# A change to a kernel

A Trainium2 kernel in raw Bass for eight cores. Each change is traced through the code before it is run; then its result is given, and at the end why.

## The inputs

From the reference program:

~~~python
D_MODEL = 1024
BATCH = 4
SEQ = 8192
DEPTH = 2
NORM_EPS = 1e-5
N_EVEN = (DEPTH + 1) // 2
N_ODD = DEPTH // 2
POOL_WINDOWS = (2, 4, 8, 16)
N_POOL_GROUPS = len(POOL_WINDOWS)
POOL_WIDTH = D_MODEL
POOL_GC = POOL_WIDTH // N_POOL_GROUPS
CONV_WIDTH = D_MODEL
CONV_K = 3
EVEN_WIDTH = POOL_WIDTH + CONV_WIDTH
EVEN_IN = POOL_WIDTH + 3 * CONV_WIDTH + EVEN_WIDTH
HEAD_DIM = 64
N_HEADS = D_MODEL // HEAD_DIM
N_KV_HEADS = 2
GROUP = N_HEADS // N_KV_HEADS
ATTN_WIDTH = N_HEADS * HEAD_DIM
KV_WIDTH = N_KV_HEADS * HEAD_DIM
ODD_IN = ATTN_WIDTH + 2 * KV_WIDTH + ATTN_WIDTH
WINDOW = 128
Q_BLOCK = 128
ROPE_THETA = 500000.0
ROT_DIMS = HEAD_DIM // 4
def setup_inputs(seed: int = 0) -> dict:
    key = jax.random.key(seed)
    ks = jax.random.split(key, 16)
    nrm = jax.random.normal
    f32 = jnp.float32
    x = nrm(ks[0], (BATCH, SEQ, D_MODEL), f32)
    positions = jnp.broadcast_to(jnp.arange(SEQ, dtype=jnp.int32), (BATCH, SEQ))
    norm_g = 1.0 + 0.02 * nrm(ks[1], (DEPTH, D_MODEL), f32)
    w_in_even = nrm(ks[2], (N_EVEN, D_MODEL, EVEN_IN), f32) * D_MODEL ** -0.5
    w_pool = nrm(ks[3], (N_EVEN, N_POOL_GROUPS, POOL_GC, POOL_GC), f32) * POOL_GC ** -0.5
    pool_scale = 1.0 + 0.02 * nrm(ks[4], (N_EVEN, POOL_WIDTH), f32)
    conv_w = nrm(ks[5], (N_EVEN, CONV_K, CONV_WIDTH), f32) * CONV_K ** -0.5
    w_out_even = nrm(ks[6], (N_EVEN, EVEN_WIDTH, D_MODEL), f32) * EVEN_WIDTH ** -0.5
    w_in_odd = nrm(ks[7], (N_ODD, D_MODEL, ODD_IN), f32) * D_MODEL ** -0.5
    b_in_odd = 0.02 * nrm(ks[8], (N_ODD, ODD_IN), f32)
    attn_sinks = nrm(ks[9], (N_ODD, N_HEADS), f32)
    w_out_odd = nrm(ks[10], (N_ODD, ATTN_WIDTH, D_MODEL), f32) * ATTN_WIDTH ** -0.5
    b_out_odd = 0.02 * nrm(ks[11], (N_ODD, D_MODEL), f32)
    final_norm_g = 1.0 + 0.02 * nrm(ks[12], (D_MODEL,), f32)
    return {"x": x, "positions": positions, "norm_g": norm_g,
            "w_in_even": w_in_even, "w_pool": w_pool, "pool_scale": pool_scale,
            "conv_w": conv_w, "w_out_even": w_out_even,
            "w_in_odd": w_in_odd, "b_in_odd": b_in_odd, "attn_sinks": attn_sinks,
            "w_out_odd": w_out_odd, "b_out_odd": b_out_odd,
            "final_norm_g": final_norm_g}
~~~

## The kernel

This version passes the check below. Parts that the changes do not touch are left out, as marked.

~~~python
from contextlib import ExitStack
import numpy as np
import concourse.bass as bass
import concourse.mybir as mybir
from concourse.bass_utils import run_bass_kernel_spmd
F32 = mybir.dt.float32
BF16 = mybir.dt.bfloat16
I32 = mybir.dt.int32
AF = mybir.ActivationFunctionType
ALU = mybir.AluOpType
AX = mybir.AxisListType
NCORES = 8
DM = 1024
TOK = 4096
HALO = 128
HIST = 16
TL = HALO + TOK
EPS = 1e-5
NEG = -1.0e9
TWO_PI = 6.283185307179586
C1 = 6.28125
C2 = TWO_PI - C1
PI_SAFE = 3.1415925
HALF_PI = 1.5707963267948966
TILE_BLOCKS = [list(range(4 * i, 4 * i + 4)) for i in range(7)] + [[28], [29, 30, 31, 32]]
NT0 = len(TILE_BLOCKS)
NB0 = 33
UNITS = [("B", j) for j in range(8)] + [("A", c) for c in range(8)]
KC_ORDER = list(range(8, 16)) + list(range(8))
NT1 = 8
NB1 = 32
C_G = 0
C_PS = 16
C_CW = 24
C_BK = 48
C_BQ = 49
C_BZ = 57
C_INVF = 65
C_NEG = 66
C_MHALF = 67
C_KV = 68
NCST = 70
R_BOUT = 0
R_FG = 1024
NROW = 2048
V_BV = 0
V_NSINK = 128
NVEC = 144
W1_K, W1_V, W1_Q, W1_Z, W1_O = 0, 1, 2, 10, 18
class Signal:
    def __init__(self, step=1):
        self.step = step
        self.at = {}
        self.sem = None
        self.n = 0
    def bind(self, sem):
        self.sem = sem
        self.n = 0
    def inc(self, key):
        self.n += self.step
        self.at[key] = self.n
        return self.sem, self.step
    def of(self, key):
        return self.sem, self.at.get(key, 1)
COMPUTE = (
    "mm",
    "sq", "ybf", "foldS", "uhist", "hhist", "ucp", "silz", "hcp", "v0s", "silg", "tsin", "kcp", "kad", "qcp", "zs", "pexp",
    "es", "fsq", "fsc",
    "ident", "ropd", "foldV", "whist", "chist", "yTd", "y1d", "scan", "pcor", "pool", "abig", "cu", "v1", "v2",
    "gz", "resid", "init1", "neg", "cmb", "mx", "nm", "den", "rcp", "nrm", "gate", "finV", "rt", "vd",
    "idf", "mtri", "rs0", "rs", "uhead", "utail", "wtail", "chead", "ctail", "bmul", "ka", "kb", "kr", "kcy", "qad",
    "dm", "pu", "pl", "fin",
)
DMAS = (
    ["cstd", "pcd", "vecd", "fgd", "posd", "xh"] + ["hb%d" % i for i in range(4)] + ["tb%d" % i for i in range(3)] + ["x%d" % i for i in range(8)]
    + ["wl%d" % i for i in range(15)] + ["hs%d" % i for i in range(8)] + ["ys%d" % i for i in range(2)]
    + ["yl%d" % i for i in range(8)] + ["nt%d" % i for i in range(2)] + ["tq%d" % i for i in range(2)] + ["tk%d" % i for i in range(2)]
    + ["qd%d" % i for i in range(8)] + ["qr%d" % i for i in range(3)]
    + ["xk%d" % i for i in range(2)] + ["pT%d" % i for i in range(2)]
)
def layer0_steps():
    steps = []
    first = TILE_BLOCKS[0]
    for pair in (first[:2], first[2:], ["h"]):
        for what in ("n0s", "n0y", "n0T"):
            steps += [(what, 0, b) for b in pair]
    late = []
    for i, blocks in enumerate(TILE_BLOCKS):
        nxt = TILE_BLOCKS[i + 1] if i + 1 < NT0 else []
        for k in range(len(UNITS)):
            steps.append(("unit", i, k))
            if late:
                steps += late.pop(0)
            if k == 9:
                steps += [("n0s", i + 1, b) for b in nxt[:2]]
            if k == 11:
                steps += [("n0y", i + 1, b) for b in nxt[:2]]
        rest = nxt[2:]
        steps += [("n0T", i + 1, b) for b in nxt[:2]]
        steps += [("n0s", i + 1, b) for b in rest]
        if not nxt:
            for st, b in enumerate(blocks):
                steps.append(("op", i, b))
                if st >= 1:
                    steps.append(("n1s", i, blocks[st - 1]))
                if st >= 2:
                    steps.append(("n1T", i, blocks[st - 2]))
                if st >= 1:
                    steps.append(("n1y", i, blocks[st - 1]))
            steps += [("n1s", i, blocks[-1]), ("n1T", i, blocks[-2]), ("n1y", i, blocks[-1]), ("n1T", i, blocks[-1])]
            break
        if len(blocks) == 4:
            steps.append(("op", i, blocks[0]))
            for r in rest:
                steps += [("n0y", i + 1, r), ("n0t", i + 1, r)]
            steps += [("op", i, blocks[1]), ("n1s", i, blocks[0]), ("op", i, blocks[2])]
            steps += [("n0g", i + 1, r) for r in rest]
            steps += [("n1s", i, blocks[1]), ("op", i, blocks[3])]
        else:
            steps += [("op", i, blocks[0]), ("n1s", i, blocks[0])]
            for r in rest:
                steps += [("n0y", i + 1, r), ("n0T", i + 1, r)]
        steps += [("n1y", i, blocks[0]), ("n1t", i, blocks[0])]
        late = [[] for _ in range(len(blocks) + 1)]
        for st, b in enumerate(blocks):
            if st >= 1:
                late[st - 1] += [("n1y", i, b), ("n1t", i, b)]
            if st >= 2:
                late[st - 2].append(("n1s", i, b))
            late[st + 1] = [("n1g", i, b), ("n1w", i, b)] + late[st + 1]
    return steps
def layer1_tensor_order():
    order = [("k", -1, 0), ("v", -1, 0)] + [("q", 0, j) for j in range(4)] + [("k", 0, 0)]
    order += [("q", 0, j) for j in range(4, 8)] + [("v", 0, 0)] + [("z", 0, c) for c in range(4)]
    def fills(n):
        t = n // 4 + 1
        if n % 2:
            t, c = ((n + 1) // 4, 0) if n % 4 == 3 else (n // 4, 4)
            steps = [("z", t, c + k) for k in range(4)]
        else:
            steps = [("v", t, 0)] if n % 4 else [("k", t, 0)]
            steps += [("q", t, 2 * (n % 4) + j) for j in range(4)]
        return steps if t < NT1 else []
    for n in range(NB1 + 1):
        b, c, d = n - 1, n - 2, n - 3
        fill = fills(n)
        if n % 2:
            period = [("sv", n, 0), ("pt", b, 0), ("op", d, 1), ("sv", n, 1), ("fill", 0, 0), ("pt", b, 1), ("fill", 0, 0),
                      ("fa", c, 0), ("fill", 0, 0), ("fill", 0, 0), ("sv", n, 2), ("op", c, 0), ("sv", n, 3)]
            period += fills(n + 1)[:1]
        else:
            period = [("sv", n, 0), ("pt", b, 0), ("op", d, 1), ("sv", n, 1), ("fill", 0, 0), ("fill", 0, 0), ("fa", c, 0),
                      ("sv", n, 2), ("pt", b, 1), ("fill", 0, 0), ("sv", n, 3), ("op", c, 0), ("fill", 0, 0)]
            if n == 0:
                period.insert(0, ("fill", 0, 0))
            else:
                fill = fill[1:]
            if n == NB1:
                period = [("sv", n, 0), ("pt", b, 0), ("op", d, 1), ("sv", n, 1), ("fa", c, 0), ("sv", n, 2), ("pt", b, 1),
                          ("sv", n, 3), ("sv", n + 1, 0), ("op", c, 0), ("sv", n + 1, 1), ("op", c, 1), ("fa", b, 0),
                          ("op", b, 0), ("op", b, 1)]
        for what, m, j in period:
            if what == "fill":
                order += [fill.pop(0)] if fill else []
            elif what in ("sv", "k", "v", "q", "z") or 0 <= m < NB1:
                order.append((what, m, j))
    return order
def values_of(n, j):
    m, y = (n - 2, j + 2) if j < 2 else (n - 1, j - 2)
    return (m, y) if 0 <= m < NB1 else None
STEP_US = {"sv": 0.75, "pt": 0.0, "fa": 0.5, "op": 1.95, "k": 1.75, "q": 1.75, "z": 1.75, "v": 1.85}
AFTER = {
    "k": [("ACT", "kc", 0.1), ("SP", "kx", 0.8), ("POOL", "kr", 5.0), ("ACT", "kd", 15.0), ("SP", "tk", 15.0)],
    "q": [("DVE", "rt", 0.1), ("ACT", "qc", 0.1), ("POOL", "qa", 1.7), ("SP", "qd", 1.5), ("SP", "tq", 3.0)],
    "v": [("DVE", "vd", 0.1)],
    "z": [("ACT", "zs", 0.1)],
    "sv": [("DVE", "sv", 0.1), ("ACT", "ex", 2.9), ("POOL", "dm", 2.6)],
    "pt": [("POOL", "pl", 0.1)],
    "fa": [("DVE", "ga", 0.1)],
    "op": [("DVE", "rs", 0.1), ("ACT", "fs", 1.2), ("POOL", "fr", 3.2), ("ACT", "fn", 8.0), ("POOL", "ff", 9.5),
           ("SP", "st", 12.5), ("SP", "hl", 15.5)],
}
def layer1_orders():
    orders = {"ACT": [], "DVE": [], "POOL": [], "SP": []}
    now = 0.0
    late = {}
    for no, (what, i, j) in enumerate(layer1_tensor_order()):
        if what == "sv":
            two = (i, j - 2) if j >= 2 else (i - 1, j + 2)
            if two in late and late[two][0] > now:
                orders["ACT"].append((now, -1, ("ex",) + two))
            elif two in late:
                orders["ACT"].append(late[two] + (("ex",) + two,))
        if what == "sv" and j == 0 and i < NB1:
            if i % 4 == 1:
                orders["POOL"].append((now, no, ("kcy", i // 4, 0)))
            if i % 4 == 2:
                orders["SP"].append((now, no, ("yl", i // 4 + 2, 0)))
            if i == 0:
                orders["POOL"].append((now, no, ("fg", 0, 0)))
                orders["SP"].append((now, no, ("hl", -1, 0)))
        now += STEP_US[what]
        if what == "sv" and j == 0 and 1 <= i <= NB1:
            orders["ACT"].append((now + 3.0, no, ("es", i - 1, 0)))
        if what == "sv" and j == 1:
            table = now + 3.0
        for eng, name, lag in AFTER[what]:
            if i == NB1 - 1 and name in ("fn", "ff"):
                if name == "ff" and j:
                    orders["DVE"].append((now + lag, no, ("ff", i, j)))
                continue
            if j == 0 and name in ("fs", "fr", "fn", "ff", "st", "hl"):
                continue
            if name == "dm" and (j != 3 or i >= NB1):
                continue
            if name == "ex":
                if i < NB1:
                    late[(i, j)] = (now + lag, no)
                    if j % 2:
                        orders["SP"].append((now + lag + 1.3, no, ("pt", i, j // 2)))
                continue
            if name == "rt" and j >= 2 or name == "qc" and j < 2 or name in ("qa", "tq") and j != 1 or name == "qd" and j == 0:
                continue
            when = now + (min(lag, 6.0) if i < 0 else lag)
            if name == "zs" and (i, j // 4) != (0, 0):
                when = max(when, table)
            orders[eng].append((when, no, (name, i, j)))
    return {eng: [step for _, _, step in sorted(steps)] for eng, steps in orders.items()}
def build():
    sig = {name: Signal() for name in COMPUTE}
    sig.update({name: Signal(16) for name in DMAS})
    bank_of = {}
    write_program(sig, bank_of)
    return write_program(sig, bank_of)
def custom_ap(ap, dims):
    return type(ap)(tensor=ap.tensor, offset=ap.offset, ap=dims)
def write_program(sig, bank_of):
    nc = bass.Bass("TRN2", target_bir_lowering=False)
    stack = ExitStack()
    for name, s in sig.items():
        s.bind(stack.enter_context(nc.semaphore("s_" + name)))
    mm = sig["mm"]
    def din(name, shape, dt=F32):
        return nc.dram_tensor(name, shape, dt, kind="ExternalInput").ap()
# ... lines 245 to 257 left out
    out_d = nc.dram_tensor("out", [TOK, DM], F32, kind="ExternalOutput").ap()
    h1_d = nc.dram_tensor("h1d", [TOK, DM], F32, kind="Internal").ap()
    y1_d = nc.dram_tensor("y1d", [NB0, 128, 1024], BF16, kind="Internal").ap()
    q_d = nc.dram_tensor("qd", [2, 128, 8, 512], BF16, kind="Internal").ap()
    tab_d = nc.dram_tensor("tabd", [24, TL], F32, kind="Internal").ap()
    def sbuf(where, name, shape, dt):
        return where.enter_context(nc.sbuf_tensor(name, shape, dt))
    cst = sbuf(stack, "cstt", [128, NCST], F32)
    identb = sbuf(stack, "identb", [128, 128], BF16)
    msk = sbuf(stack, "msk", [128, 128], F32)
    ss = sbuf(stack, "ss", [128, 2, NB0 + 1], F32)
    rstd = sbuf(stack, "rstd", [128, 2, NB0 + 1], F32)
    fss = sbuf(stack, "fss", [128, 32], F32)
    frs = sbuf(stack, "frs", [128, 32], F32)
# ... lines 272 to 279 left out
    SU = [sbuf(a0, "SU%d" % i, [128, 528], F32) for i in range(2)]
    SW = [sbuf(a0, "SW%d" % i, [128, 512], F32) for i in range(2)]
    SZ = [sbuf(a0, "SZ%d" % i, [128, 512], F32) for i in range(2)]
# ... lines 283 to 299 left out
    XP = sbuf(a1, "XP", [32, 512], F32)
# ... lines 301 to 305 left out
    P = sbuf(a1, "P", [128, 2, 2, 8, 128], BF16)
    PF = sbuf(a1, "PF", [128, 2, 8, 128], BF16)
    PU = sbuf(a1, "PU", [128, 2, 8, 128], BF16)
    PL = sbuf(a1, "PL", [128, 2, 8, 128], BF16)
# ... lines 310 to 317 left out
    ps = stack.enter_context(nc.psum_tensor("ps", [128, 8, 512], F32))
    def col(i):
        return cst[:, i:i + 1]
    def we_chunk(kind, idx, part):
        if kind == "B":
            return we[:, 4 * idx + part, :]
        return we[:, 32 + 8 * part + idx, :]
    def nblk(i):
        return len(TILE_BLOCKS[i])
    l0 = layer0_steps()
    l1 = layer1_orders()
    yslot = {}
    yprev = {}
    order = [(s[0][1], s[2]) for s in l0 if s[0] in ("n0y", "n1y")]
    squares = [(s[0][1], s[2]) for s in l0 if s[0] in ("n0s", "n1s")]
    by_dma = {(s[0][1], s[2]) for s in l0 if s[0] in ("n0t", "n1t")}
    for no, who in enumerate(order):
        yslot[who] = no % 2
        yprev[who] = order[no - 2] if no >= 2 else None
    hslot = {b: b % 8 for b in range(NB0)}
    hslot["h"] = 7
    def ncol(b):
        return NB0 if b == "h" else b
    def transposed(who):
        return sig["nt%d" % yslot[who]].of(who) if who in by_dma else mm.of(("nT",) + who)
    def unit_no(i, k):
        return i * len(UNITS) + k
    def unit_free(i, k):
        no = unit_no(i, k) - 2
        if no < 0:
            return []
        j, kk = divmod(no, len(UNITS))
        if UNITS[kk][0] == "B":
            return [("bmul", (j, kk)), ("ctail", (j, kk))]
        return [("abig", (j, kk)), ("utail", (j, kk)), ("wtail", (j, kk))]
    LAST0 = NT0 - 1
    last_unit = (LAST0, len(UNITS) - 1)
    block = stack.enter_context(nc.Block())
    def layer0_done(e):
        for b in range(25, 33):
            e.wait_ge(*sig["hs%d" % (b % 8)].of(b))
        e.wait_ge(*sig["ys1"].of(31))
        e.wait_ge(*sig["ys0"].of(32))
        e.wait_ge(*sig["ybf"].of(("1", 32)))
        e.wait_ge(*sig["bmul"].of((LAST0, 7)))
        e.wait_ge(*sig["abig"].of(last_unit))
        e.wait_ge(*sig["wtail"].of(last_unit))
    def table_rows(lo, rows, t0, n):
        return tab_d[lo:lo + rows, t0:t0 + n]
    @block.sync
    def _(e):
        e.dma_start(out=cst[:], in_=cst_d).then_inc(*sig["cstd"].inc(0))
        e.dma_start(out=SU[0][:, 0:264].bitcast(I32), in_=pos16).then_inc(*sig["posd"].inc(0))
        def load_x(b):
            if b != "h" and b >= 8:
                e.wait_ge(*sig["ybf"].of(("1", b - 8)))
                if b > 8:
                    e.wait_ge(*sig["hs%d" % (b % 8)].of(b - 8))
            if b == 7:
                e.wait_ge(*sig["ybf"].of(("0", "h")))
            e.dma_start(out=h[:, hslot[b], :], in_=x_ext[HIST + 128 * b:HIST + 128 * b + 128, :]).then_inc(
                *sig["x%d" % hslot[b]].inc(b))
        def tables_q(i):
            if i:
                e.wait_ge(*sig["rt"].of((i - 1, 1)))
            for g, lo in enumerate((0, 16)):
                src = table_rows(lo, 8, 128 + 512 * i, 512)
                e.dma_start(out=tq[:, g, :], in_=custom_ap(src, [[0, 16], [TL, 8], [1, 512]])).then_inc(
                    *sig["tq%d" % g].inc(i))
        def tables_k(i):
            t0, n = (0, 128) if i < 0 else (128 + 512 * i, 512)
            if i >= 0:
                e.wait_ge(*sig["kb"].of(i - 1))
            src = custom_ap(table_rows(0, 8, t0, n), [[0, 4], [TL, 8], [1, n]])
            e.dma_start(out=tk[:, 0, 0:n], in_=src).then_inc(*sig["tk0"].inc(i))
            for x in range(2):
                src = custom_ap(table_rows(8 + 8 * x, 8, t0, n), [[0, 2], [TL, 8], [1, n]])
                e.dma_start(out=tk[16 * x:16 * x + 16, 1, 0:n], in_=src).then_inc(*sig["tk1"].inc((i, x)))
        for b in TILE_BLOCKS[0]:
            load_x(b)
        e.dma_start(out=h[0:16, 7, :], in_=x_ext[0:16, :]).then_inc(*sig["xh"].inc(0))
        e.dma_start(out=pcorr[:], in_=pcorr_d).then_inc(*sig["pcd"].inc(0))
        for what, i, b in l0:
            if what == "unit" and b == 3 and i + 1 < NT0:
                if i == 0:
                    e.wait_ge(*mm.of(("gb", 0, 3)))
                for nb in TILE_BLOCKS[i + 1]:
                    load_x(nb)
            if what == "n1y" and b >= 1:
                e.wait_ge(*sig["resid"].of((0, b, 1)))
                e.dma_start(out=h1_d[128 * (b - 1):128 * b, :], in_=h[:, hslot[b], :]).then_inc(
                    *sig["hs%d" % hslot[b]].inc(b))
            if what in ("n0t", "n1t"):
                who = (what[1], b)
                e.wait_ge(*sig["ybf"].of(who))
                if what == "n0t":
                    e.wait_ge(*mm.of(("z", i - 1, len(UNITS) - 1)))
                    dst = yT[:, TILE_BLOCKS[i].index(b), :, :]
                else:
                    e.wait_ge(*(sig["ys%d" % (b % 2)].of(b - 2) if b >= 2 else mm.of(("fold", 3, 3))))
                    dst = y1s[:, b % 2, :].rearrange("p (k t) -> p k t", k=8)
                e.dma_start(out=dst, in_=ybuf[:, yslot[who], :], transpose=True).then_inc(*sig["nt%d" % yslot[who]].inc(who))
            if what in ("n1T", "n1w"):
                e.wait_ge(*sig["y1d"].of(b))
                e.dma_start(out=y1_d[b], in_=y1s[:, b % 2, :]).then_inc(*sig["ys%d" % (b % 2)].inc(b))
            if (what, i, b) == ("unit",) + last_unit:
# ... lines 424 to 427 left out
                for g in range(3):
                    e.wait_ge(*sig["tb%d" % g].of(0))
                tables_k(-1)
                tables_q(0)
                e.dma_start(out=vec[:], in_=vec_d).then_inc(*sig["vecd"].inc(0))
                for st in range(4):
                    e.wait_ge(*sig["ys%d" % ((1 + st) % 2)].of(1 + st))
                    e.dma_start(out=yL[:, 0, st, :, :].rearrange("p k t -> p (k t)"), in_=y1_d[1 + st]).then_inc(
                        *sig["yl%d" % st].inc(st))
        def load_yL(i):
            for st in range(4):
                b = 4 * i + st
                e.wait_ge(*sig["ys%d" % ((1 + b) % 2)].of(1 + b))
                e.dma_start(out=yL[:, i % 2, st, :, :].rearrange("p k t -> p (k t)"), in_=y1_d[1 + b]).then_inc(
                    *sig["yl%d" % (4 * (i % 2) + st)].inc(b))
        def load_h(n):
            if n >= 5:
                e.wait_ge(*sig["hs%d" % (n % 5)].of(("out", n - 5)))
            e.wait_ge(*sig["hb%d" % ((n + 1) % 4)].of(n + 1))
            e.dma_start(out=h1[:, n % 5, :], in_=h1_d[128 * n:128 * n + 128, :]).then_inc(*sig["x%d" % (n % 5)].inc(("1", n)))
        for what, i, j in l1["SP"]:
            if what == "tq" and i + 1 < NT1:
                tables_q(i + 1)
            if what == "tk" and i + 1 < NT1:
                tables_k(i + 1)
            if what == "yl" and i < NT1:
                e.wait_ge(*mm.of(("zl", i - 2, 7)))
                load_yL(i)
            if what == "hl":
                if i < 0:
                    layer0_done(e)
                    for n in range(5):
                        load_h(n)
                elif i + 5 < NB1:
                    load_h(i + 5)
            if what == "kx":
                n = 128 if i < 0 else 512
# ... lines 465 to 504 left out
    def _(e):
        emptied = {}
        count = [0]
        def claim(banks, key, *ends):
            for b in banks:
                for name, k in emptied.get(b, ()):
                    e.wait_ge(*sig[name].of(k))
            for b in banks:
                emptied[b] = ends
            bank_of[key] = banks[0]
            return banks[0]
        def ring():
            b = count[0] % 6
            count[0] += 1
            return [b]
        def proj(key, w, src, n, ends):
            b = claim(ring(), key, *ends)
            wk = w.rearrange("p (k n) -> p k n", k=8)
            for kc in range(8):
                r = e.matmul(out=ps[:, b, 0:n], lhsT=wk[:, kc, :], rhs=src(kc), start=kc == 0, stop=kc == 7)
            r.then_inc(*mm.inc(key))
        def transposes(key, ends, src, banks):
            b = claim(banks, key, *ends)
            p = ps[:, b, :].bitcast(BF16)
            for kc in range(8):
                r = e.transpose(out=p[:, kc * 128:(kc + 1) * 128], in_=src[:, kc * 128:(kc + 1) * 128], identity=identb[:])
            r.then_inc(*mm.inc(key))
        e.wait_ge(*sig["ident"].of(0))
        for what, i, b in l0:
            if what == "n0T" and b == "h":
                e.wait_ge(*sig["ybf"].of(("0", "h")))
                bk = claim(ring(), ("nT", "0", "h"), ("yTd", "h"))
# ... lines 537 to 540 left out
                r.then_inc(*mm.inc(("nT", "0", "h")))
            elif what in ("n0T", "n1T"):
                ly = what[1]
                e.wait_ge(*sig["ybf"].of((ly, b)))
                transposes(("nT", ly, b), [("yTd" if ly == "0" else "y1d", b)], ybuf[:, yslot[(ly, b)], :], ring())
            if what == "unit":
# ... lines 547 to 553 left out
                if i == 0:
# ... lines 555 to 577 left out
                    bk = claim(ring(), ("hist",) + u, ("chist" if kind == "B" else "uhist", u))
                    for o, (_, part) in enumerate(names):
                        w = we_chunk(kind, idx, part).rearrange("p (k n) -> p k n", k=8)
                        for kc in range(8):
# ... lines 582 to 586 left out
                else:
                    parts = [("u", [("ucp", u)]), ("z", [("silz", u)])]
                for part, (name, ends) in enumerate(parts):
                    proj((name,) + u, we_chunk(kind, idx, part), lambda kc: yT[:, 0:nb, kc, :], 128 * nb, ends)
            if what == "op":
                st = TILE_BLOCKS[i].index(b)
                for nh in range(2):
                    bk = claim(ring(), ("op", 0, b, nh), ("resid", (0, b, nh)))
                    for o, kc in enumerate(KC_ORDER):
                        if st == 0 and nh == 0:
                            e.wait_ge(*(sig["bmul"].of((i, kc - 8)) if kc >= 8 else sig["abig"].of((i, 8 + kc))))
# ... lines 598 to 604 left out
        def proj_bank():
            pj[0] += 1
            return [4 + pj[0] % 4]
        def proj1(key, w, src, n, ends):
            b = claim(proj_bank(), key, *ends)
            wk = w.rearrange("p (k n) -> p k n", k=8)
            for kc in range(8):
                r = e.matmul(out=ps[:, b, 0:n], lhsT=wk[:, kc, :], rhs=src(kc), start=kc == 0, stop=kc == 7)
            r.then_inc(*mm.inc(key))
        def y_tile(i):
            if i < 0:
                return lambda kc: yL[:, 1, 0, kc, :]
            return lambda kc: yL[:, i % 2, :, kc, :]
        arrived = set()
        for what, i, j in layer1_tensor_order():
            n = 128 if i < 0 else 512
            if what in "kqv" and i >= 0 and i not in arrived:
                arrived.add(i)
                for st in range(4):
                    e.wait_ge(*sig["yl%d" % (4 * (i % 2) + st)].of(4 * i + st))
# ... lines 625 to 695 left out
    def _(e):
        def act(out, in_, func, **kw):
            return e.activation(out=out, in_=in_, func=func, **kw)
        e.wait_ge(*sig["cstd"].of(0))
        e.wait_ge(*sig["ropd"].of("sin"))
        act(SU[0][:, 0:264], SW[0][:, 0:264], AF.Sin).then_inc(*sig["tsin"].inc("sin"))
# ... lines 702 to 708 left out
        for what, i, b in l0:
            if what in ("n0s", "n1s"):
# ... lines 711 to 715 left out
                elif b == "h":
                    e.wait_ge(*sig["xh"].of(0))
                else:
                    e.wait_ge(*sig["x%d" % hslot[b]].of(b))
# ... lines 720 to 733 left out
            if what == "unit":
# ... lines 735 to 738 left out
                if i == 0:
                    if b == 0:
                        for g in range(3):
                            e.wait_ge(*sig["tb%d" % g].of(0))
                    if b == 8:
                        for g in range(4):
# ... lines 745 to 751 left out
                    if kind == "B":
                        e.copy(out=hch[:, idx, :], in_=ps[:, hb, 30:32]).then_inc(*sig["hhist"].inc(u))
                    else:
                        act(ucar[:, idx, :], ps[:, hb, 0:16], AF.Copy, scale=col(C_PS + idx)).then_inc(*sig["uhist"].inc(u))
                for name, k in unit_free(i, b):
                    e.wait_ge(*sig[name].of(k))
# ... lines 758 to 770 left out
        for what, i, j in l1["ACT"]:
# ... lines 772 to 828 left out
    def _(e):
        def tt(out, a, b, op):
            return e.tensor_tensor(out=out, in0=a, in1=b, op=op)
        def stt(out, a, s, b, op0, op1):
            return e.scalar_tensor_tensor(out=out, in0=a, scalar=s, in1=b, op0=op0, op1=op1)
        e.wait_ge(*sig["idf"].of(1))
        e.tensor_copy(out=identb[:], in_=SW[1][:, 0:128]).then_inc(*sig["ident"].inc(0))
        e.wait_ge(*sig["mtri"].of("msk"))
        e.wait_ge(*sig["cstd"].of(0))
        e.wait_ge(*sig["posd"].of(0))
        step = [0]
        def mark(ins, key=None):
            step[0] += 1
            k = key or step[0]
            ins.then_inc(*sig["ropd"].inc(k))
            e.wait_ge(*sig["ropd"].of(k))
# ... lines 845 to 847 left out
        def wrap(r, key):
            mark(e.tensor_scalar(out=tmp, in0=r, scalar1=PI_SAFE, scalar2=-TWO_PI, op0=ALU.is_gt, op1=ALU.mult))
            mark(tt(r, r, tmp, ALU.add))
            mark(e.tensor_scalar(out=tmp, in0=r, scalar1=-PI_SAFE, scalar2=TWO_PI, op0=ALU.is_lt, op1=ALU.mult))
            mark(tt(r, r, tmp, ALU.add))
            mark(e.tensor_scalar(out=r, in0=r, scalar1=PI_SAFE, scalar2=-PI_SAFE, op0=ALU.min, op1=ALU.max), key)
# ... lines 854 to 860 left out
        for what, i, b in l0:
# ... lines 862 to 867 left out
            if what in ("n0T", "n1T"):
# ... lines 869 to 872 left out
                if b == "h":
                    tt(yTh[:], p[:, 0:128].rearrange("p (k t) -> p k t", k=8), g.to_broadcast([128, 8, 16]),
                       ALU.mult).then_inc(*sig["yTd"].inc("h"))
                    continue
                p = p.rearrange("p (k t) -> p k t", k=8)
                g = g.to_broadcast([128, 8, 128])
                if ly == "0":
                    if i:
                        e.wait_ge(*mm.of(("z", i - 1, len(UNITS) - 1)))
                    tt(yT[:, TILE_BLOCKS[i].index(b), :, :], p, g, ALU.mult).then_inc(*sig["yTd"].inc(b))
                else:
# ... lines 884 to 888 left out
            if what == "unit":
# ... lines 890 to 893 left out
                if i == 0:
                    if b == 0:
                        for g in range(3):
                            e.wait_ge(*sig["tb%d" % g].of(0))
                    if b == 8:
                        for g in range(4):
# ... lines 900 to 908 left out
                    else:
                        w = 2 << (idx // 2)
                        e.wait_ge(*sig["uhist"].of(u))
                        e.tensor_reduce(out=wcar[:, idx:idx + 1], in_=ucar[:, idx, 16 - w:16], axis=AX.X,
                                        op=ALU.add).then_inc(*sig["whist"].inc(u))
                for name, k in unit_free(i, b):
                    e.wait_ge(*sig[name].of(k))
                if kind == "A":
# ... lines 917 to 920 left out
                    e.tensor_tensor_scan(out=SW[s][:, 0:n], data0=SU[s][:, 16:16 + n], data1=SU[s][:, 16 - w:16 - w + n],
                                         initial=wcar[:, idx:idx + 1], op0=ALU.add, op1=ALU.subtract).then_inc(
                        *sig["scan"].inc(u))
                    e.wait_ge(*sig["scan"].of(u))
                    if i == 0:
                        if b == 8:
                            e.wait_ge(*sig["pcd"].of(0))
                        g = idx // 2
                        tt(SW[s][:, 128:144], SW[s][:, 128:144], pcorr[:, 16 * g:16 * g + 16], ALU.mult).then_inc(
# ... lines 930 to 939 left out
                else:
# ... lines 941 to 946 left out
                    e.wait_ge(*sig["chead"].of(u))
                    stt(SZ[s][:, 0:n], SU[s][:, 1:1 + n], col(C_CW + 8 + idx), SZ[s][:, 0:n], ALU.mult, ALU.add).then_inc(
                        *sig["v1"].inc(u))
                    e.wait_ge(*sig["v1"].of(u))
                    stt(SZ[s][:, 0:n], SU[s][:, 0:n], col(C_CW + idx), SZ[s][:, 0:n], ALU.mult, ALU.add).then_inc(
                        *sig["v2"].inc(u))
                    e.wait_ge(*sig["silg"].of(u))
                    e.wait_ge(*mm.of(("gb",) + u))
                    tt(SW[s][:, 0:n], ps[:, bank_of[("gb",) + u], 0:n], SW[s][:, 0:n], ALU.mult).then_inc(*sig["gz"].inc(u))
            if what == "op":
                for nh in range(2):
                    e.wait_ge(*mm.of(("op", 0, b, nh)))
                    e.wait_ge(*sig["ybf"].of(("0", b)))
                    hv = h[:, hslot[b], 512 * nh:512 * nh + 512]
                    tt(hv, ps[:, bank_of[("op", 0, b, nh)], :], hv, ALU.add).then_inc(*sig["resid"].inc((0, b, nh)))
        e.wait_ge(*mm.of(("op", 0, 32, 1)))
        e.memset(vaug[:, :, :, :, 64:65], 1.0).then_inc(*sig["init1"].inc("vo"))
        nsink = vec[:, V_NSINK:V_NSINK + 16]
        e.wait_ge(*sig["vecd"].of(0))
        e.tensor_scalar(out=nsink, in0=nsink, scalar1=-1.0, scalar2=None, op0=ALU.mult).then_inc(*sig["init1"].inc("ns"))
        e.wait_ge(*sig["init1"].of("ns"))
        for what, i, j in l1["DVE"]:
            if what == "rt":
                ba = bank_of[("ql", i, j)]
                e.wait_ge(*mm.of(("ql", i, j)))
                if j == 0:
                    for g in range(2):
                        e.wait_ge(*sig["tq%d" % g].of(i))
                    if i:
                        e.wait_ge(*sig["qad"].of((i - 1, 1)))
                stt(rt[:, 2 * j, :], ps[:, ba, :], col(C_BQ + j), tq[:, j, :], ALU.add, ALU.mult).then_inc(
                    *sig["rt"].inc((i, j, 0)))
                stt(rt[:, 2 * j + 1, :], ps[:, ba, :], col(C_BQ + j), tq[:, 1 - j, :], ALU.add, ALU.mult).then_inc(
                    *sig["rt"].inc((i, j)))
            if what == "vd":
# ... lines 982 to 990 left out
                tt(dst, ps[:, bank_of[("vl", i)], 0:128 * nb].rearrange("p (b k d) -> p b k d", b=nb, k=2),
                   vec[:, V_BV:V_BV + 128].rearrange("p (k d) -> p k d", k=2).unsqueeze(1).to_broadcast([128, nb, 2, 64]),
                   ALU.add).then_inc(*sig["vd"].inc(i))
            if what == "sv":
                val = values_of(i, j)
                if i < NB1:
# ... lines 997 to 1000 left out
                    if i == 0:
                        e.tensor_scalar(out=old, in0=old, scalar1=col(C_NEG), scalar2=None, op0=ALU.add).then_inc(
                            *sig["neg"].inc(j))
                        e.wait_ge(*sig["neg"].of(j))
                    e.copy_predicated(out=old, mask=msk[:].bitcast(I32).unsqueeze(1).unsqueeze(1).to_broadcast(
                        [128, 2, 2, 128]), data=new).then_inc(*sig["cmb"].inc((i, j)))
                if val:
# ... lines 1008 to 1013 left out
                    if m:
                        e.wait_ge(*sig["nrm"].of((m - 1, y)))
                    tt(sm.unsqueeze(2), pv[:, :, 64:65], es[:, m % 2, 4 * y:4 * y + 4].unsqueeze(2), ALU.add).then_inc(
                        *sig["den"].inc(val))
                if i < NB1:
# ... lines 1019 to 1024 left out
                if i < NB1:
# ... lines 1026 to 1028 left out
                    stt(nm[:, i % 2, 4 * j:4 * j + 4], mx, -0.125, nsink[:, 4 * j:4 * j + 4],
                        ALU.mult, ALU.min).then_inc(*sig["nm"].inc((i, j)))
                if val:
                    e.wait_ge(*sig["rcp"].of(val))
# ... lines 1033 to 1046 left out
            if what == "rs":
# ... lines 1048 to 1050 left out
                hv = h1[:, i % 5, 512 * j:512 * j + 512]
                tt(hv, ps[:, bank_of[("op", 1, i, j)], :], hv, ALU.add).then_inc(*sig["resid"].inc((1, i, j)))
            if what == "ff":
                e.wait_ge(*sig["rs"].of(("f", i)))
                e.wait_ge(*sig["fgd"].of(0))
                hv = h1[:, i % 5, :]
                stt(hv, hv, frs[:, i:i + 1], fgr[:], ALU.mult, ALU.mult).then_inc(*sig["finV"].inc(i))
    @block.gpsimd
    def _(e):
        def load(no, key, dst, src):
            e.dma_start(out=dst, in_=src).then_inc(*sig["wl%d" % no].inc(key))
        def four(t, lo):
            return t[:, lo:lo + 4, :].rearrange("p c n -> p (c n)")
        def load0(no):
            if no < 8:
                load(no, 0, four(we, 4 * no), wB[no])
            elif no < 10:
                load(no, 0, four(we, 32 + 4 * (no - 8)), wut[no - 8])
            elif no == 10:
                load(no, 0, y1s[:, :, :].rearrange("p a b -> p (a b)"), wpl)
            elif no < 13:
                load(no, 0, four(we, 40 + 4 * (no - 11)), wzA[no - 11])
            elif no < 17:
                q = (2, 3, 0, 1)[no - 13]
                load((13, 14, 0, 1)[q], "wo%d" % q, four(wo, 4 * q), woe[q])
        e.wait_ge(*sig["cstd"].of(0))
        e.memset(SW[1][:, 0:128], 0.0).then_inc(*sig["idf"].inc(0))
        e.wait_ge(*sig["idf"].of(0))
        e.affine_select(out=SW[1][:, 0:128], in_=SW[1][:, 0:128], pattern=[[-1, 128]], compare_op=ALU.not_equal, fill=1.0,
                        base=0, channel_multiplier=1).then_inc(*sig["idf"].inc(1))
        e.memset(msk[:], 1.0).then_inc(*sig["mtri"].inc("one"))
        e.wait_ge(*sig["mtri"].of("one"))
        e.affine_select(out=msk[:], in_=msk[:], pattern=[[-1, 128]], compare_op=ALU.is_ge, fill=0.0, base=0,
                        channel_multiplier=1).then_inc(*sig["mtri"].inc("msk"))
        def add_bias(b):
            e.wait_ge(*sig["hs%d" % hslot[b]].of(b))
            e.dma_start(out=h1_d[128 * (b - 1):128 * b, :], in_=rowc_d[:, R_BOUT:R_BOUT + 1024],
                        accum_op=ALU.add).then_inc(*sig["hb%d" % (b % 4)].inc(b))
        e.wait_ge(*sig["x0"].of(0))
        e.wait_ge(*sig["x1"].of(1))
        load0(0)
        load0(1)
        nload = [2]
        for what, i, b in l0:
            if what in ("n0s", "n1s"):
                ly = what[1]
                p = 16 if b == "h" else 128
                c = ncol(b)
                e.wait_ge(*sig["sq"].of((ly, b)))
                r = rstd[0:p, int(ly), c:c + 1]
                e.tensor_scalar(out=r, in0=ss[0:p, int(ly), c:c + 1], scalar1=EPS, scalar2=None, op0=ALU.add).then_inc(
                    *sig["rs0"].inc((ly, b)))
                e.wait_ge(*sig["rs0"].of((ly, b)))
                e.tensor_tensor(out=r, in0=r, in1=cst[0:p, C_MHALF:C_MHALF + 1], op=ALU.pow).then_inc(
                    *sig["rs"].inc((ly, b)))
            if what == "unit":
# ... lines 1107 to 1116 left out
                if i == 0 and b < 2:
                    for g in range(3):
                        e.wait_ge(*sig["tb%d" % g].of(0))
                if kind == "A":
                    e.wait_ge(*(sig["utail"].of((i - 1, b)) if i else sig["uhist"].of(u)))
# ... lines 1122 to 1132 left out
                    e.wait_ge(*sig["chead"].of(u))
                    e.wait_ge(*sig["cu"].of(u))
                    e.tensor_copy(out=ccar[:, idx, :], in_=SU[s][:, n:n + 2]).then_inc(*sig["ctail"].inc(u))
                    e.wait_ge(*sig["gz"].of(u))
                    if i and b == 0:
                        e.wait_ge(*mm.of(("op", 0, TILE_BLOCKS[i - 1][-1], 1)))
                    e.tensor_tensor(out=big[:, 8 + idx, 0:n], in0=SW[s][:, 0:n], in1=SZ[s][:, 0:n], op=ALU.mult).then_inc(
                        *sig["bmul"].inc(u))
                if i == LAST0 and 1 <= b <= 7:
                    e.wait_ge(*mm.of(("gb", LAST0, b - 1)))
                    if b <= 4:
                        load(b + 1, "w1", four(w1, 4 * (b - 1)), wio[:, 4096 * (b - 1):4096 * b])
                    elif b == 5:
                        e.dma_start(out=w1[:, 16:18, :].rearrange("p c n -> p (c n)"), in_=wio[:, 16384:18432]).then_inc(
                            *sig["wl6"].inc("w1"))
                    else:
                        load(b + 1, "w1", four(w1, W1_O + 4 * (b - 6)), woo[b - 6])
            if what in ("n1T", "n1w") and b >= 4:
                add_bias(b - 3)
        for b in range(30, 33):
            add_bias(b)
        for what, i, j in l1["POOL"]:
            if what == "kr":
                n = 128 if i < 0 else 512
                e.wait_ge(*sig["kcp"].of(i))
                e.wait_ge(*sig["tk0"].of(i))
                for x in range(2):
                    e.wait_ge(*sig["xk%d" % x].of(i))
                kr = Kc[0:32, 0:n]
                e.tensor_tensor(out=kr, in0=kr, in1=tk[:, 0, 0:n], op=ALU.mult).then_inc(*sig["ka"].inc(i))
                e.wait_ge(*sig["tk1"].of((i, 1)))
                e.tensor_tensor(out=XP[:, 0:n], in0=XP[:, 0:n], in1=tk[:, 1, 0:n], op=ALU.mult).then_inc(*sig["kb"].inc(i))
                e.wait_ge(*sig["kb"].of(i))
                e.tensor_tensor(out=kr, in0=kr, in1=XP[:, 0:n], op=ALU.add).then_inc(*sig["kr"].inc(i))
            if what == "kcy" and 0 <= i < NT1 - 1:
                e.wait_ge(*sig["kad"].of(i))
                e.wait_ge(*sig["vd"].of(i))
                if i >= 1:
                    e.wait_ge(*mm.of(("sc", 4 * (i - 1), 3)))
                    e.wait_ge(*mm.of(("pv", 4 * (i - 1), 3)))
                e.tensor_copy(out=Kbd[:, (i + 1) % 2, 0, :, :], in_=Kbd[:, i % 2, 4, :, :]).then_inc(*sig["kcy"].inc((i, 0)))
                e.tensor_copy(out=vaug[:, (i + 1) % 2, 0, :, :], in_=vaug[:, i % 2, 4, :, :]).then_inc(
                    *sig["kcy"].inc((i, 1)))
            if what == "qa":
                e.wait_ge(*sig["rt"].of((i, 1)))
                for p in range(2):
                    if i >= 1:
                        e.wait_ge(*sig["qd%d" % p].of(i - 1))
                    a, c = ((0, 2), (3, 1))[p]
                    e.tensor_tensor(out=qs[:, p, :], in0=rt[:, a, :], in1=rt[:, c, :],
                                    op=(ALU.subtract, ALU.add)[p]).then_inc(*sig["qad"].inc((i, p)))
            if what == "dm":
                e.wait_ge(*sig["nm"].of((i, 3)))
                if i >= 2:
                    e.wait_ge(*sig["es"].of(i - 2))
                e.tensor_tensor(out=dm[:, i % 2, :], in0=nm[:, i % 2, :], in1=vec[:, V_NSINK:V_NSINK + 16],
                                op=ALU.subtract).then_inc(*sig["dm"].inc(i))
            if what == "fg":
                layer0_done(e)
                e.dma_start(out=fgr[:], in_=rowc_d[:, R_FG:R_FG + 1024]).then_inc(*sig["fgd"].inc(0))
            if what == "pl":
                e.wait_ge(*sig["pT%d" % j].of(i))
                if i >= 1:
                    e.wait_ge(*mm.of(("pv", i - 1, 2 * j + 1)))
                e.affine_select(out=PU[:, j, :, :], in_=PF[:, j, :, :], pattern=[[0, 8], [-1, 128]], compare_op=ALU.is_gt,
                                fill=0.0, base=0, channel_multiplier=1).then_inc(*sig["pu"].inc((i, j)))
                e.affine_select(out=PL[:, j, :, :], in_=PF[:, j, :, :], pattern=[[0, 8], [1, 128]], compare_op=ALU.is_ge,
                                fill=0.0, base=0, channel_multiplier=-1).then_inc(*sig["pl"].inc((i, j)))
            if what == "fr":
                e.wait_ge(*sig["fsq"].of(i))
                e.tensor_scalar(out=frs[:, i:i + 1], in0=fss[:, i:i + 1], scalar1=EPS, scalar2=None, op0=ALU.add).then_inc(
                    *sig["rs0"].inc(("f", i)))
                e.wait_ge(*sig["rs0"].of(("f", i)))
                e.tensor_tensor(out=frs[:, i:i + 1], in0=frs[:, i:i + 1], in1=col(C_MHALF), op=ALU.pow).then_inc(
                    *sig["rs"].inc(("f", i)))
            if what == "ff":
                hv = h1[:, i % 5, :]
                e.wait_ge(*sig["fsc"].of(i))
                e.wait_ge(*sig["fgd"].of(0))
                e.tensor_tensor(out=hv, in0=hv, in1=fgr[:], op=ALU.mult).then_inc(*sig["fin"].inc(i))
    stack.close()
    return nc
def _blk(w, cols):
    sub = w[:, cols]
    return np.ascontiguousarray(sub.reshape(8, 128, len(cols)).transpose(1, 0, 2).reshape(128, 8 * len(cols)))
def prepare(inputs):
    f = np.float32
# ... lines 1220 to 1267 left out
    for core in range(NCORES):
# ... lines 1269 to 1285 left out
        in_maps.append({
            "x_ext": xe, "pos16": np.ascontiguousarray(np.tile(pe.reshape(16, TL // 16), (8, 1))),
# ... lines 1288 to 1293 left out
_CACHE = {}
def kernel(**inputs):
    if "nc" not in _CACHE:
        _CACHE["nc"] = build()
    in_maps = prepare(inputs)
    res = run_bass_kernel_spmd(_CACHE["nc"], in_maps, core_ids=list(range(NCORES)))
    out = np.empty((4, 8192, DM), np.float32)
    for c in range(NCORES):
        b, half = c // 2, c % 2
        out[b, half * TOK:(half + 1) * TOK] = res.results[c]["out"]
    return out
~~~

## The check

Each version is built for the chip and then run in the instruction-level simulator with its race detector on. The run must end, and the outputs must be finite and agree with the reference within bounds. A version can fail by a data race, a semaphore race, a deadlock, NaN or inf, wrong values, a read of memory that it has not written, or a refusal by the build. The simulator fills memory that was never written with NaN and refuses most reads of bytes that still belong to an earlier tile.

## Change 1, to the kernel above

~~~diff
--- before.py
+++ after.py
@@ -29,6 +29,7 @@
 KC_ORDER = list(range(8, 16)) + list(range(8))
 NT1 = 8
 NB1 = 32
+LATE_BIAS = 25
 C_G = 0
 C_PS = 16
 C_CW = 24
@@ -72,7 +73,7 @@
     "dm", "pu", "pl", "fin",
 )
 DMAS = (
-    ["cstd", "pcd", "vecd", "fgd", "posd", "xh"] + ["hb%d" % i for i in range(4)] + ["tb%d" % i for i in range(3)] + ["x%d" % i for i in range(8)]
+    ["cstd", "pcd", "vecd", "fgd", "posd", "xh"] + ["hb%d" % i for i in range(8)] + ["tb%d" % i for i in range(3)] + ["x%d" % i for i in range(8)]
     + ["wl%d" % i for i in range(15)] + ["hs%d" % i for i in range(8)] + ["ys%d" % i for i in range(2)]
     + ["yl%d" % i for i in range(8)] + ["nt%d" % i for i in range(2)] + ["tq%d" % i for i in range(2)] + ["tk%d" % i for i in range(2)]
     + ["qd%d" % i for i in range(8)] + ["qr%d" % i for i in range(3)]
@@ -109,17 +110,30 @@
                     steps.append(("n1y", i, blocks[st - 1]))
             steps += [("n1s", i, blocks[-1]), ("n1T", i, blocks[-2]), ("n1y", i, blocks[-1]), ("n1T", i, blocks[-1])]
             break
-        if len(blocks) == 4:
-            steps.append(("op", i, blocks[0]))
-            for r in rest:
-                steps += [("n0y", i + 1, r), ("n0t", i + 1, r)]
-            steps += [("op", i, blocks[1]), ("n1s", i, blocks[0]), ("op", i, blocks[2])]
-            steps += [("n0g", i + 1, r) for r in rest]
-            steps += [("n1s", i, blocks[1]), ("op", i, blocks[3])]
-        else:
-            steps += [("op", i, blocks[0]), ("n1s", i, blocks[0])]
-            for r in rest:
-                steps += [("n0y", i + 1, r), ("n0T", i + 1, r)]
+        if len(blocks) != 4 or len(nxt) != 4:
+            rest_T = [("n0T", i + 1, b) for b in rest]
+            for st, b in enumerate(blocks):
+                steps.append(("op", i, b))
+                if st == 0:
+                    steps += [("n0y", i + 1, r) for r in rest]
+                if st >= 1:
+                    steps.append(("n1s", i, blocks[st - 1]))
+                if rest_T:
+                    steps.append(rest_T.pop(0))
+                if st >= 2:
+                    steps.append(("n1T", i, blocks[st - 2]))
+                if st >= 1:
+                    steps.append(("n1y", i, blocks[st - 1]))
+            steps += rest_T
+            late = [[("n1s", i, blocks[-1])] + ([("n1T", i, blocks[-2])] if len(blocks) > 1 else [])
+                    + [("n1y", i, blocks[-1])], [("n1T", i, blocks[-1])]]
+            continue
+        steps.append(("op", i, blocks[0]))
+        for r in rest:
+            steps += [("n0y", i + 1, r), ("n0t", i + 1, r)]
+        steps += [("op", i, blocks[1]), ("n1s", i, blocks[0]), ("op", i, blocks[2])]
+        steps += [("n0g", i + 1, r) for r in rest]
+        steps += [("n1s", i, blocks[1]), ("op", i, blocks[3])]
         steps += [("n1y", i, blocks[0]), ("n1t", i, blocks[0])]
         late = [[] for _ in range(len(blocks) + 1)]
         for st, b in enumerate(blocks):
@@ -130,8 +144,8 @@
             late[st + 1] = [("n1g", i, b), ("n1w", i, b)] + late[st + 1]
     return steps
 def layer1_tensor_order():
-    order = [("k", -1, 0), ("v", -1, 0)] + [("q", 0, j) for j in range(4)] + [("k", 0, 0)]
-    order += [("q", 0, j) for j in range(4, 8)] + [("v", 0, 0)] + [("z", 0, c) for c in range(4)]
+    order = [("k", -1, 0), ("v", -1, 0)] + [("q", 0, j) for j in range(6)] + [("k", 0, 0)]
+    order += [("q", 0, j) for j in range(6, 8)] + [("v", 0, 0)] + [("z", 0, c) for c in range(4)]
     def fills(n):
         t = n // 4 + 1
         if n % 2:
@@ -194,6 +208,8 @@
         if what == "sv" and j == 0 and i < NB1:
             if i % 4 == 1:
                 orders["POOL"].append((now, no, ("kcy", i // 4, 0)))
+            if 0 <= LATE_BIAS + i - 2 < NB0 and i >= 2:
+                orders["POOL"].append((now, no, ("ab", LATE_BIAS + i - 2, 0)))
             if i % 4 == 2:
                 orders["SP"].append((now, no, ("yl", i // 4 + 2, 0)))
             if i == 0:
@@ -221,7 +237,9 @@
                 continue
             if name == "rt" and j >= 2 or name == "qc" and j < 2 or name in ("qa", "tq") and j != 1 or name == "qd" and j == 0:
                 continue
-            when = now + (min(lag, 6.0) if i < 0 else lag)
+            when = now + (lag if i >= 0 else 11.5 if name == "kd" else min(lag, 6.0))
+            if name == "kd" and i == 0:
+                when = now + 10.0
             if name == "zs" and (i, j // 4) != (0, 0):
                 when = max(when, table)
             orders[eng].append((when, no, (name, i, j)))
@@ -443,7 +461,7 @@
         def load_h(n):
             if n >= 5:
                 e.wait_ge(*sig["hs%d" % (n % 5)].of(("out", n - 5)))
-            e.wait_ge(*sig["hb%d" % ((n + 1) % 4)].of(n + 1))
+            e.wait_ge(*sig["hb%d" % ((n + 1) % 8)].of(n + 1))
             e.dma_start(out=h1[:, n % 5, :], in_=h1_d[128 * n:128 * n + 128, :]).then_inc(*sig["x%d" % (n % 5)].inc(("1", n)))
         for what, i, j in l1["SP"]:
             if what == "tq" and i + 1 < NT1:
@@ -1085,7 +1103,7 @@
         def add_bias(b):
             e.wait_ge(*sig["hs%d" % hslot[b]].of(b))
             e.dma_start(out=h1_d[128 * (b - 1):128 * b, :], in_=rowc_d[:, R_BOUT:R_BOUT + 1024],
-                        accum_op=ALU.add).then_inc(*sig["hb%d" % (b % 4)].inc(b))
+                        accum_op=ALU.add).then_inc(*sig["hb%d" % (b % 8)].inc(b))
         e.wait_ge(*sig["x0"].of(0))
         e.wait_ge(*sig["x1"].of(1))
         load0(0)
@@ -1148,9 +1166,8 @@
                     else:
                         load(b + 1, "w1", four(w1, W1_O + 4 * (b - 6)), woo[b - 6])
             if what in ("n1T", "n1w") and b >= 4:
-                add_bias(b - 3)
-        for b in range(30, 33):
-            add_bias(b)
+                if b - 3 < LATE_BIAS:
+                    add_bias(b - 3)
         for what, i, j in l1["POOL"]:
             if what == "kr":
                 n = 128 if i < 0 else 512
@@ -1187,6 +1204,8 @@
                     e.wait_ge(*sig["es"].of(i - 2))
                 e.tensor_tensor(out=dm[:, i % 2, :], in0=nm[:, i % 2, :], in1=vec[:, V_NSINK:V_NSINK + 16],
                                 op=ALU.subtract).then_inc(*sig["dm"].inc(i))
+            if what == "ab":
+                add_bias(i)
             if what == "fg":
                 layer0_done(e)
                 e.dma_start(out=fgr[:], in_=rowc_d[:, R_FG:R_FG + 1024]).then_inc(*sig["fgd"].inc(0))
~~~

### Trace

1. Hunks in order.
 a. `LATE_BIAS = 25`, a new constant.
 b. Semaphores `hb0..hb3` become `hb0..hb7`.
 c. `layer0_steps`: tiles 6 (blocks 24..27, next tile [28]) and 7 (block 28, next tile 29..32) leave the DMA path `n1t/n1g/n1w` for `n1T`. This touches `ybuf` slots, `y1s`, PSUM ring banks 0..5, `nt`, `ys`, `y1d`.
 d. Layer-1 tensor order: six `q` projections before `("k",0,0)`, touching banks 4..7.
 e. New POOL steps `ab`, keyed by block.
 f. `kd` times: 11.5 for tile -1, 10.0 for tile 0. This moves ACT order around `Kc` and `Kbd`.
 g. `load_h` and `add_bias` index `hb` modulo 8.
 h. POOL in layer 0 adds the bias only for blocks below 25, and the loop over 30..32 goes.
 i. POOL handles `ab` with `add_bias(i)`.

2. Bias coverage. In layer 0, `n1T/n1w` with `b >= 4` calls `add_bias(b - 3)` for `b - 3 < 25`: b=4 gives 1, b=14 gives 11, b=27 gives 24, b=28 and later give none. `ab` is emitted for `sv(i,0)` with `i >= 2` and `25 + i - 2 < 33`: i=2 gives 25, i=5 gives 28, i=9 gives 32, i=10 none. Blocks 1..32 each get one add. A second copy of `sv(i,0)` with i in 2..9 would double one, but each period has a single `("sv", n, 0)`.

3. Does `load_h` reach a block before its bias? `load_h(n)` waits `hb[(n+1)%8].of(n+1)`. The first five are blocks 1..5, issued in layer 0. Block 25 is n=24, called at `hl` of i=19, while its `ab` stands at period 2; block 32 is n=31, called at i=26, with `ab` at period 9. The increments on `hb1` are 1, 9, 17, 25, so the wait is for 64; on `hb0` they are 8, 16, 24, 32. Both sides use modulo 8. The accumulate reads and rewrites its HBM rows, and only its own block's rows, after `hs` for that block; the reader waits on `hb`.

4. Could a shared `hb` count be met by a mixture? The Trainium skill's DMA page says that two DMAs in flight on one semaphore can fill each other's count. The add of 9 may be issued while 1 is unfinished in principle; before the change it was 1 and 5. The distance doubles, and the last blocks are issued much later, so no new mixture is created. Widening to eight only reduces sharing; nothing printed proves the older sharing harmless on the chip.

5. The wait inside late `add_bias`: `hs[hslot[b]].of(b)`, where `hs0..hs4` are also raised by `("out", n)` stores in layer 1. For b=32 at period 9, `hs0` may already be above its target, because out(0) has ended. Can an out increment substitute for the layer-0 store? SP calls `layer0_done` at `hl` -1, ahead of its `h1` loads and so of any out store, and that waits all eight of `hs` for 25..32. POOL also passes `layer0_done` at `fg` in period 0, before `ab` at period 2. The threshold is therefore always first met by the store of b.

6. Layer-0 sequence, by hand. Tile 6: op24; op25, n1s24, n1y24; op26, n1s25, n1T24, n1y25; op27, n1s26, n1T25, n1y26. `late` is [n1s27, n1T26, n1y27], [n1T27], popped after units (7,0) and (7,1). Tile 7: n0T29, n0T30, n0s31, n0s32, op28, n0y31, n0y32, n0T31, then n0T32. `late` is [n1s28, n1y28], [n1T28], popped in tile 8. No block is lost: 24..28 each have n1s, n1y, n1T once.

7. `ybuf` has two slots and `yprev` is two back. Sequence: n1y22, n1y23, n0y28, n1y24, 25, 26, 27, n0y29, n0y30, n0y31, n0y32, n1y28, n1y29. Does each earlier occupant's transpose stand before its successor? n1y25 needs n0T28, before op24. n1y26 needs n1T24, in the previous op step. n1y27 needs n1T25. n0y29 needs n1T26 and n0y30 needs n1T27, at units 0 and 1, while they run at k=11. n0y31 needs n0T29; n1y28 needs n0T31; n1y29 needs n0T32; n1y30 needs n1T28. All precede in step order, so no cycle arises. `transposed()` picks `mm` for these because `by_dma` is computed from the same list.

8. `y1s` and `ys`: n1T24 uses slot 0, last stored by n1w22, in the late steps of tile 6's units 0..4. SP stores n1T24 after `y1d`, then 25, 26 in order, so `ys0` counts 22, 24, 26, 28 in sequence. The DVE wait for slot reuse is in left-out lines 884-888, already used by n1T for 29..32.

9. h slots: at unit (7,3), `load_x(29..32)` waits ybf and hs of 21..24. n1y24 and its store are in tile 6, ahead of it. At `n1T27`, POOL's `add_bias(24)` waits `hs0` for 24, issued by SP at n1y24. SP's `n1T26` wait on `y1d` depends on PE, DVE and `ys0` of 24, already issued. POOL at unit (7,0) waits op27 on PE, which is earlier too. That wait graph runs backwards only.

10. Layer-1 times. Ends: k(-1) 1.75, v 3.6, q0 5.35, q1 7.1, q2 8.85, q3 10.6, q4 12.35, q5 14.1, k0 15.85, q6 17.6, q7 19.35, v0 21.2, z0..z3 22.95..28.2. ACT: kc(-1) 1.85, qc2 8.95, qc3 10.7, qc4 12.45, kd(-1) 13.25, qc5 14.2, kc(0) 15.95, qc6 17.7, qc7 19.45, zs 23.05 and 24.8, kd(0) 25.85. Does kc(0) overwrite `Kc` before kd(-1) has read it? 13.25 precedes 15.95, so the program order on ACT is right. kd(0) at 25.85 precedes kc(1) at 30.05.

11. Is kd(-1) waiting for anything behind it? POOL `kr(-1)` is at 6.75, needing `xk` from SP `kx(-1)` at 2.55 and `tk` from layer 0. `kr(0)` is at 20.85, before kd(0); its `kx(0)` is at 16.65 on SP, after qd5 at 15.6, and its table load `tk` at 7.75 waits `kb(-1)`. qd6 on SP needs qc6, behind kc(0), which is fed by PE k0. No ring.

12. Banks: k(-1) 5, v 6, q0 7, q1 4, q2 5, q3 6, q4 7, q5 4, k0 5, q6 6, q7 7, v0 4. `claim` waits the emptier: q4 waits `rt` of q0, k0 waits `qcp` of q2, v0 waits q5. All emptiers stand earlier in their queues, and `bank_of` is keyed, not assumed. Weights arrive in chunk order, and q among themselves keep their order.

13. The removed loop also made POOL wait `hs` for 30..32 (and 26..29) before layer 1. Do POOL's early writes, `kr` into `Kc`/`XP` and `qa` into `qs`, then need them because those share bytes with `h`? `Kc` and `XP` are first written by ACT and a SP DMA and POOL follows them through `kcp` and `xk`. `qs` from POOL follows `rt`, which follows PE and DVE, not the `hs` DMAs. Allocation lines 272-317 are partly left out, so the overlap of `qs` and `h` cannot be settled here. PU, PL, dm and fgr come with or after `layer0_done` in `fg`.

14. Weighing: counts, orders and slots agree throughout, and no certain fault was met. The riskiest new access is the late accumulate into `h1_d`, closed by `e.wait_ge(*sig["hb%d" % ((n + 1) % 8)].of(n + 1))` against its reader and by the `hs` wait against its writer. The remaining possibility is a data race from the lost `hs` waits of step 13. A pass is the forecast.

Verdict before the run: it passes the check (chance of passing: 77 in 100).

### Result

The version passed the check. It also gave the right result on a Trainium2 chip.

## Why change 1 passed

A near version failed with a semaphore race:

~~~text
SemaphoreRace: SP (I-1073) waits for semaphore $174 s_hb1 >= 112, which can be met by Pool (I-20589) (incremented it to 112) and also by Pool (I-20681) (incremented it to 128): on hardware the wait may pass after either.
~~~

From that version to this one:

~~~diff
--- before.py
+++ after.py
@@ -74,5 +74,5 @@
 )
 DMAS = (
-    ["cstd", "pcd", "vecd", "fgd", "posd", "xh"] + ["hb%d" % i for i in range(4)] + ["tb%d" % i for i in range(3)] + ["x%d" % i for i in range(8)]
+    ["cstd", "pcd", "vecd", "fgd", "posd", "xh"] + ["hb%d" % i for i in range(8)] + ["tb%d" % i for i in range(3)] + ["x%d" % i for i in range(8)]
     + ["wl%d" % i for i in range(15)] + ["hs%d" % i for i in range(8)] + ["ys%d" % i for i in range(2)]
     + ["yl%d" % i for i in range(8)] + ["nt%d" % i for i in range(2)] + ["tq%d" % i for i in range(2)] + ["tk%d" % i for i in range(2)]
@@ -462,5 +462,5 @@
             if n >= 5:
                 e.wait_ge(*sig["hs%d" % (n % 5)].of(("out", n - 5)))
-            e.wait_ge(*sig["hb%d" % ((n + 1) % 4)].of(n + 1))
+            e.wait_ge(*sig["hb%d" % ((n + 1) % 8)].of(n + 1))
             e.dma_start(out=h1[:, n % 5, :], in_=h1_d[128 * n:128 * n + 128, :]).then_inc(*sig["x%d" % (n % 5)].inc(("1", n)))
         for what, i, j in l1["SP"]:
@@ -1104,5 +1104,5 @@
             e.wait_ge(*sig["hs%d" % hslot[b]].of(b))
             e.dma_start(out=h1_d[128 * (b - 1):128 * b, :], in_=rowc_d[:, R_BOUT:R_BOUT + 1024],
-                        accum_op=ALU.add).then_inc(*sig["hb%d" % (b % 4)].inc(b))
+                        accum_op=ALU.add).then_inc(*sig["hb%d" % (b % 8)].inc(b))
         e.wait_ge(*sig["x0"].of(0))
         e.wait_ge(*sig["x1"].of(1))
~~~

The easiest place to break is the reuse of `hb` semaphores by the late bias adds. The line that keeps it right is `.then_inc(*sig["hb%d" % (b % 8)].inc(b))`, with its reader's `(n + 1) % 8` and the eight names.

Under modulo 4, `hb1` serves 1, 5, 9, 13, 17, 21, 25, 29. At 16 each, block 25 brings it to 112 and block 29 to 128. That identifies the reported wait as `load_h(24)` and the two Pool instructions as the adds of 25 and 29. Both are `ab` steps, at periods 2 and 6. Nothing in Pool's step waits for add 25 before issuing add 29. Under modulo 8, `hb1` ends at block 25 (64) and 29 goes to `hb5`, so 25..32 each take a different semaphore and each is its last user.

The rule comes from the message and from the Trainium skill's DMA page: use one semaphore per in-flight slot, since a later DMA's engine completions can fill an earlier one's count. Older pairs, such as 17 and 25 on `hb1`, still share; no message names them. The printed code does not show why they are accepted.

No chip run of the near version is shown.

The trace in hindsight. The forecast was right. Step 14 named the `hb` line, but step 4 missed why it matters. Its "the last blocks are issued much later, so no new mixture is created" is false reasoning: the near version issues them equally late, and 25 (112) mixes with 29 (128). Width eight separates them.

Step 13's "30..32 (and 26..29)" leaves out 25: late blocks are 25..32. The removed loop itself covered only 30..32; before the change, 25..29 were added through `add_bias(b - 3)`. Its doubt about `qs` and `h` rested on left-out allocation; the pass shows no race in the simulated run. Step 12's bank numbers assume an unprinted start of `pj`; step 8's slot wait is left out too.

Steps 2, 3, 5, 6, 7, 9, 10 and 11 recount correctly.

To carry over. When DMAs are moved later so that they run alongside their readers' waits, list which of them share a semaphore, compute each wait's count, and check that no later unordered increment can also meet it.
